# A change to a kernel

A Trainium2 kernel in raw Bass. Each change is traced through the code before it is run; then its result is given, and at the end why.

## The inputs

From the reference program:

~~~python
D_MODEL = 1024
BATCH = 1
SEQ = 1024
DEPTH = 1
SSM_WIDTH = D_MODEL // 2
SSM_GROUP = 16
SSM_GROUPS = SSM_WIDTH // SSM_GROUP
SSM_STATE = 64
N_HEADS = 8
HEAD_DIM = 64
ATTN_WIDTH = N_HEADS * HEAD_DIM
KV_DIM = HEAD_DIM
IDX_HEADS = 4
IDX_DIM = 64
INDEX_TOPK = 256
Q_BLOCK = 128
N_BRANCH = 2
D_FF = -(-8 * D_MODEL // (3 * 256)) * 256
RMS_EPS = 1e-6
DT_MIN = 1e-3
DT_MAX = 1e-1
IN_SIZES = (SSM_WIDTH, ATTN_WIDTH, KV_DIM, KV_DIM, IDX_HEADS * IDX_DIM, IDX_DIM, IDX_HEADS, N_BRANCH * D_MODEL)
IN_COLS = sum(IN_SIZES)
IN_SPLITS = tuple(int(s) for s in np.cumsum(IN_SIZES)[:-1])
DEPTH_2 = 2
SSD_HEAD_DIM = 64
SSD_WIDTH = D_MODEL
SSD_HEADS = SSD_WIDTH // SSD_HEAD_DIM
SSD_GROUPS = 4
SSD_STATE = 128
SSD_CONV = 4
SSD_CHUNK = 128
SSD_CONV_CH = SSD_WIDTH + 2 * SSD_GROUPS * SSD_STATE
DA_QK_DIM = 64
DA_V_DIM = 128
DA_HEADS = D_MODEL // DA_V_DIM
DA_QK_WIDTH = DA_HEADS * 2 * DA_QK_DIM
DA_WIDTH = DA_HEADS * DA_V_DIM
REL_BUCKETS = 32
REL_MAX_DIST = 128
def setup_inputs(seed=0):
    out = dict(first_inputs(seed))
    for name, value in second_inputs(seed + 1).items():
        if name != "x":
            out[name + "_2"] = value
    return out
def setup_inputs(seed=0):
    import zlib
    import numpy as np
    out = dict(_drawn_inputs(seed))
    spreads = {}
    factors = {'norm1_g': 3.127,
     'A_re': 8.0,
     'B_re': 3.105,
     'B_im': 3.172,
     'C_re': 3.15,
     'C_im': 3.205,
     'b_glu': 8.0,
     'q_norm_g': 8.0,
     'k_norm_g': 8.0,
     'idx_k_norm_g': 6.019}
    for name, (base, spread) in spreads.items():
        noise = np.random.default_rng([zlib.crc32(name.encode()), seed]).standard_normal(out[name].shape)
        drawn = base * np.exp(spread * noise) if base else spread * noise
        out[name] = __import__('jax').numpy.asarray(drawn.astype(out[name].dtype))
    for name, factor in factors.items():
        out[name] = (out[name] * factor).astype(out[name].dtype)
    return out
~~~

## The kernel

This version passes the check below. Parts that the changes do not touch are left out, as marked.

~~~python
from contextlib import ExitStack
import numpy as np
import concourse.bass as bass
from concourse import mybir
from concourse.alu_op_type import AluOpType as ALU
F32 = mybir.dt.float32
F32R = mybir.dt.float32r
U32 = mybir.dt.uint32
ACT = mybir.ActivationFunctionType
AX = mybir.AxisListType
P = 128
L = 1024
D = 1024
TT = L // P
# ... lines 15 to 17 left out
DMA = 16
# ... lines 19 to 46 left out
    def sb(self, name, shape, dt=F32, side="left"):
        return self.ctx.enter_context(self.nc.sbuf_tensor(f"{self.tag}_{name}", shape, dt, side=side))
    def ps(self, name, shape, dt=F32):
        return self.ctx.enter_context(self.nc.psum_tensor(f"{self.tag}_{name}", shape, dt))
    def sem(self, name):
        sem = self.signals.enter_context(self.nc.semaphore(f"{self.tag}_{name}"))
        self.numbers.append(sem.num)
        return sem
    def store_sem(self, name):
        return self.nc.alloc_semaphore(f"{self.tag}_{name}")
class Link:
    def __init__(self, eng, sem):
        self.eng, self.sem, self.base, self.n = eng, sem, 0, 0
    def __call__(self, ins):
        self.mark(ins)
        self.wait()
    def mark(self, ins):
        ins.then_inc(self.sem, 1)
        self.n += 1
    def wait(self):
        self.eng.wait_ge(self.sem, self.base + self.n)
    def turn(self, r, per):
        self.start, self.per = self.base + self.n, per
        self.base, self.n = self.start + r * per, 0
    def end(self, turns):
        assert self.n == self.per, (self.n, self.per)
        self.base, self.n = self.start + turns * self.per, 0
# ... lines 74 to 105 left out
    def __init__(self, pl, cols, loads, raw=None):
# ... lines 107 to 109 left out
        assert sum(src.shape[1] for src in loads) == cols
# ... lines 111 to 116 left out
class FirstItems:
    def __init__(self, nc, tag, AT, W, n=2, room=None, shared=None):
        self.n, self.AT, self.W = n, AT, W
# ... lines 120 to 124 left out
            self.sa = [pl.sb(f"sa{i}", [P, 2, NC], F32R, side="right") for i in range(n)]
            self.sw = [pl.sb(f"sw{i}", [P, 2, D], F32R, side="right") for i in range(n)]
# ... lines 127 to 134 left out
    def load(self, eng):
        for i in range(self.n):
            eng.dma_start(self.a[:, i, :], self.AT[i * P:(i + 1) * P, 0:NC]).then_inc(self.loaded[i], DMA)
            eng.dma_start(self.w[:, i, :], self.W[i * P:(i + 1) * P, :]).then_inc(self.loaded[i], DMA)
# ... lines 139 to 151 left out
class FirstTiles:
    def __init__(self, AT, W, place, raw_a, raw_w, flat):
        self.n, self.AT, self.W = len(raw_a), AT, W
# ... lines 155 to 163 left out
    def load(self, eng):
        for i in range(self.n):
            eng.dma_start(self.a[i], self.AT[i * P:(i + 1) * P, 0:NC]).then_inc(self.loaded[i], DMA)
            eng.dma_start(self.w[i], self.W[i * P:(i + 1) * P, 0:NC]).then_inc(self.loaded[i], DMA)
# ... lines 168 to 170 left out
    def load_ahead(self, eng):
        for i, (a, w) in enumerate(self.ahead):
            rows = slice((self.n + i) * P, (self.n + i + 1) * P)
            eng.dma_start(a, self.AT[rows, 0:NC]).then_inc(self.ahead_ld[i], DMA)
            eng.dma_start(w, self.W[rows, 0:NC]).then_inc(self.ahead_ld[i], DMA)
# ... lines 176 to 214 left out
        self.B = {n: pl.sb(f"X_{n}", [P, 2, KH, NC], F32R) for n in ("B22", "T1", "T2")}
# ... lines 216 to 258 left out
def input_norm(nc, tag, x, g, XT, ident, pre, ss, scratch):
    with Place(nc, tag) as pl:
# ... lines 261 to 279 left out
        with nc.Block(no_gpsimd_drain=True) as block:
            @block.sync
            def _(sp):
# ... lines 283 to 288 left out
                ss.load(sp)
# ... lines 290 to 316 left out
            def _(dve):
                def inverse(p):
                    s = slice(p * HT, (p + 1) * HT)
# ... lines 320 to 327 left out
                def lower(p, k):
                    dve.wait_ge(hi, p * KD + k + 1)
                    at = slice(p * NC, (p + 1) * NC)
# ... lines 331 to 349 left out
            def _(pool):
                pl.clear_left(pool)
                for q in range(PARTS):
                    at = slice(q * KQ, (q + 1) * KQ)
# ... lines 354 to 357 left out
S_GROUPS, S_CH, S_N = 32, 16, 64
S_J = S_GROUPS // 2
S_T = 8
S_C = L // S_T
S_W = S_GROUPS * S_CH
S_E, S_CP = 2 * S_J * S_C, 2 * S_J * (S_T + 1) * S_CH
class StateSpace:
    def __init__(self, pl, late, src):
        self.src = src
        self.BC = pl.sb("s_BC", [P, 4, S_J, S_CH])
        self.Bn, self.Cn = self.BC[:, 0:2, :, :], self.BC[:, 2:4, :, :]
        self.cB = late.sb("s_cB", [P, 2, S_J, S_CH], side="right")
        self.wide = late.sb("s_wide", [P, S_CP], side="right")
        self.Wn = late.sb("s_Wn", [P, 2, S_J, S_T, S_CH], side="right")
        self.E = self.wide[:, 0:S_E].rearrange("p (a j c) -> p a j c", a=2, c=S_C)
        self.CP = self.wide[:, :].rearrange("p (a j k q) -> p a j k q", a=2, j=S_J, q=S_CH)
        self.half = S_J * S_C // 2
        self.t = pl.sb("s_t", [P, 2, self.half + S_J * S_CH])
        self.small = pl.sb("s_small", [P, 28, S_J])
# ... lines 377 to 379 left out
        self.PW = pl.sb("s_PW", [P, 2, S_T + 1, S_J])
        self.loaded = pl.sem("s_parameters_loaded")
        self.loads = 2
    def load(self, eng):
        n = 3 * S_J
        eng.dma_start(self.small[:, 0:3, :], self.src[:, 0:n].rearrange("p (a j) -> p a j", a=3)).then_inc(self.loaded, DMA)
        eng.dma_start(self.BC[:, :, :, :], self.src[:, n:].rearrange("p (a j c) -> p a j c", a=4, c=S_CH)).then_inc(self.loaded, DMA)
    def cmul(self, eng, ln, o, a, b, shape, neg=False, at0=0):
# ... lines 388 to 391 left out
        ln.mark(eng.tensor_tensor(u, a[0], b[0], ALU.mult))
        ln(eng.tensor_tensor(v, a[1], b[1], ALU.mult))
        ln(eng.tensor_tensor(o[0], u, v, ALU.subtract))
        ln.mark(eng.tensor_tensor(u, a[0], b[1], ALU.mult))
# ... lines 396 to 400 left out
class HeadRows:
    EARLY, WIDTH = 4, 964
    def __init__(self, place, gains):
        self.gains, self.place = gains, place
        self.raw = place.sb("first_raw", [P, KD, NC], side="right")
        self.stage = place.sb("stage", [P, 4, NC], side="right")
        self.gain = place.sb("gc", [P, 8], side="right")
        flat = self.raw[:, :, :].rearrange("p k n -> p (k n)")
        self.rows = [flat[:, t * self.WIDTH:(t + 1) * self.WIDTH] for t in range(self.EARLY)]
# ... lines 410 to 412 left out
        self.out_st = [place.sem(f"projection_stored{b}") for b in range(4)]
# ... lines 414 to 424 left out
    def wait_stores(self, sp, groups):
        for b in range(4):
            sp.wait_ge(self.out_st[b], groups // 4 * DMA)
        sp.wait_ge(self.cp_st, DMA)
def wide_of(q):
    return q.unsqueeze(2).to_broadcast([P, S_J, S_CH])
def first_projection(nc, tag, XT, segments, pre, ss, kept, head, p1):
    G, B = 8, 4
# ... lines 433 to 438 left out
    at, PW, cB, CP, Wn, E = ss.at, ss.PW, ss.cB, ss.CP, ss.Wn, ss.E
    shape = (P, S_J, S_CH)
    def pw(k):
        return PW[:, 0, k, :], PW[:, 1, k, :]
    with Place(nc, tag) as pl:
        raw, stage, out_st, cp_st = pre.raw, head.stage, head.out_st, head.cp_st
        ws = [pre.ws, pl.sb("ws", [P, 2, KD, NC], F32R)]
        acc = pl.ps("acc", [P, B, NC])
# ... lines 447 to 450 left out
        moved = pl.sem("group_moved")
# ... lines 452 to 459 left out
        with nc.Block(no_gpsimd_drain=True) as block:
            @block.sync
            def _(sp):
# ... lines 463 to 469 left out
                for i in range(N):
                    b = i % B
                    sp.wait_ge(moved, i + 1)
                    (seg, col, width), g = chunks[i // G], i % G
                    sp.dma_start(seg[1][g * P:(g + 1) * P, col:col + width], stage[:, b, :width]).then_inc(out_st[b], DMA)
                    if i == G - 2:
                        sp.wait_ge(e_made, 1)
                        sp.dma_start(kept["E"], ss.wide[:, 0:S_E]).then_inc(e_st, DMA)
                        sp.dma_start(kept["m8"], at["m8"]).then_inc(e_st, DMA)
# ... lines 479 to 484 left out
                    if i == N - 1:
                        sp.wait_ge(cp_made, 1)
                        sp.dma_start(kept["CP"], ss.wide[:, :]).then_inc(cp_st, DMA)
            @block.vector
            def _(dve):
# ... lines 490 to 514 left out
                def rotate(v_, u_):
                    ss.cmul(dve, link, (at[v_[0]], at[v_[1]]), (at[u_[0]], at[u_[1]]), (at[u_[0]], at[u_[1]]), (P, S_J))
                dve.wait_ge(ss.loaded, ss.loads * DMA)
# ... lines 518 to 556 left out
                while n < S_C:
                    f = [at[q].unsqueeze(2).to_broadcast([P, S_J, n]) for q in u_]
                    ss.cmul(dve, link, (E[:, 0, :, n:2 * n], E[:, 1, :, n:2 * n]), (E[:, 0, :, 0:n], E[:, 1, :, 0:n]), f,
                            (P, S_J, n))
# ... lines 561 to 586 left out
                for n in (1, 2, 4):
                    f = [q.unsqueeze(1).to_broadcast([P, n, S_J]) for q in pw(n)]
                    ss.cmul(dve, link, (PW[:, 0, n + 1:2 * n + 1, :], PW[:, 1, n + 1:2 * n + 1, :]),
                            (PW[:, 0, 1:n + 1, :], PW[:, 1, 1:n + 1, :]), f, (P, n, S_J))
                ss.cmul(dve, link, (cB[:, 0, :, :], cB[:, 1, :, :]), (ss.Bn[:, 0, :, :], ss.Bn[:, 1, :, :]),
                        (wide_of(at["cr"]), wide_of(at["ci"])), shape)
                dve.sem_inc(powers, 1)
                dve.wait_ge(e_st, 2 * DMA)
                for k in range(S_T + 1):
                    if k == 1:
                        split_weights(2)
                    ss.cmul(dve, link, (CP[:, 0, :, k, :], CP[:, 1, :, k, :]), (ss.Cn[:, 0, :, :], ss.Cn[:, 1, :, :]),
                            [wide_of(q) for q in pw(k)], shape, neg=True)
                dve.sem_inc(cp_made, 1)
            @block.tensor
            def _(pe):
                for i in range(N):
                    c, g, s = i // G, i % G, i // G % 2
                    width = chunks[c][2]
                    if c and g == 0:
                        pe.wait_ge(split, c)
                    if i >= B:
                        pe.wait_ge(moved, i - B + 1)
                    split_product(pe, acc[:, i % B, :width], lambda p, k: XT[:, p, k, g * P:(g + 1) * P],
                                  lambda p, k: ws[s][:, p, k, :width], range(KD)).then_inc(summed, 1)
            @block.scalar
            def _(act):
                for i in range(N):
# ... lines 615 to 619 left out
                    act.activation(stage[:, b, :width], acc[:, b, :width], seg[3]).then_inc(moved, 1)
# ... lines 621 to 625 left out
            def _(pool):
# ... lines 627 to 630 left out
                for s in range(S_T):
                    ss.cmul(pool, link, (Wn[:, 0, :, s, :], Wn[:, 1, :, s, :]), (cB[:, 0, :, :], cB[:, 1, :, :]),
                            [wide_of(q) for q in pw(S_T - 1 - s)], shape, at0=ss.half)
MADE = ("P5", "P7", "P4", "P6")
REDUCED = ("P1", "P2", "P6", "P5", "P7", "P3", "P4")
INTO = {"P1": (0, 0, 0), "P2": (1, 0, 0), "P6": (0, 0, 1), "P5": (1, 1, 1), "P7": (0, 1, 1), "P3": (1, 0, 1), "P4": (0, 1, 0)}
def reduce_blocks(nc, tag, AT, W, TW, res, out, g, begun, spare, long, short, turns=None, XT=None, pre=None, after=(), sums_stored=(), room=None, banks=None):
    K = W.shape[0]
    KP = K // P // 2
# ... lines 640 to 660 left out
    with Place(nc, tag) as pl:
# ... lines 662 to 680 left out
        acc = pl.ps("acc", [P, 2, HT, NC]) if banks is None else banks[:, :, :].rearrange("p (b t) n -> p b t n", b=2)
        def bank(k):
            return acc[:, 1 - k // HT, k % HT, :]
# ... lines 684 to 698 left out
        out_st = pl.store_sem("out_stored")
# ... lines 700 to 725 left out
        def wait_loaded(eng, j):
            eng.wait_ge(item_ld[(j - F0) % R], sum(loads[j % R if j % R >= F0 else j % R + R:j + 1:R]) * DMA)
# ... lines 728 to 739 left out
        with nc.Block(no_gpsimd_drain=True) as block:
# ... lines 741 to 822 left out
            def _(act):
                def square(n, t, cols, row, wait):
                    act.wait_ge(added, wait)
# ... lines 826 to 875 left out
            def _(dve):
                def add(name, t):
                    b, late, right = INTO[name]
                    part = y[:, late * HT + t, right * NC:(right + 1) * NC]
                    if t == 0 and name in ("P1", "P6", "P5", "P4"):
                        wait_loaded(dve, part_of[late, right])
# ... lines 882 to 884 left out
                    dve.tensor_tensor(part, acc[:, b, t, :], part, ALU.add).then_inc(added, 1)
# ... lines 886 to 979 left out
def reduce_tokens_seven(nc, tag, AT, W, res, out, g, begun, turns, X7, W_next, merged):
    K = W.shape[0]
# ... lines 982 to 985 left out
    with Place(nc, tag) as pl:
# ... lines 987 to 991 left out
        acc = pl.ps("acc", [P, HT, 2, NC])
# ... lines 993 to 1006 left out
        out_st = [pl.store_sem(f"out_stored{q}") for q in range(2)]
# ... lines 1008 to 1013 left out
        late = pl.sem("second_half_moved")
# ... lines 1015 to 1032 left out
        with nc.Block(no_gpsimd_drain=True) as block:
            @block.sync
            def _(sp):
# ... lines 1036 to 1039 left out
                for i in range(F0, N):
# ... lines 1041 to 1045 left out
                    sp.dma_start(w[:, s, :], W[k * P:(k + 1) * P, :]).then_inc(ld[s], DMA)
# ... lines 1047 to 1084 left out
            def _(act):
# ... lines 1086 to 1098 left out
                def move_late(i):
                    k = LATE[i]
                    act.wait_ge(turned, KD + i + 1)
                    act.activation(feature(1, k), tokens(pT[:, k, :]), ACT.Copy, scale=gc[:, k:k + 1]).then_inc(late, 1)
# ... lines 1103 to 1136 left out
            def _(dve):
# ... lines 1138 to 1185 left out
                for j in range(KH):
                    r11, r12, r22 = feature(0, j), feature(1, j), feature(1, j + KH)
                    dve.wait_ge(late, 2 * j + 2)
# ... lines 1189 to 1221 left out
def swiglu_up(nc, tag, X7, Wg, Wu, hT, begun, outputs):
# ... lines 1223 to 1230 left out
    with Place(nc, tag) as pl:
# ... lines 1232 to 1239 left out
        acc = pl.ps("acc", [P, 2, 3, NC])
# ... lines 1241 to 1260 left out
        out_st = [pl.store_sem(f"out_stored{s}") for s in range(2)]
# ... lines 1262 to 1275 left out
        with nc.Block(no_gpsimd_drain=True) as block:
            @block.sync
            def _(sp):
                def load_blocks(b):
                    W, _, k = blocks[b]
# ... lines 1281 to 1283 left out
                    for q in range(2):
                        sp.dma_start(room[b % 2][:, 2 * q:2 * q + 2, :].rearrange("p a n -> p (a n)"),
                                     W[(q * KP + k) * P:(q * KP + k + 1) * P, :]).then_inc(b_ld[b % 2], DMA)
# ... lines 1287 to 1339 left out
            def _(act):
# ... lines 1341 to 1359 left out
                def keep_first(c):
# ... lines 1361 to 1363 left out
                    act.activation(p1[:, :], acc[:, c % 2, 0, :], ACT.Copy).then_inc(p1_kept, 1)
# ... lines 1365 to 1400 left out
            def _(dve):
# ... lines 1402 to 1405 left out
                def sum_first(c):
# ... lines 1407 to 1409 left out
                    dve.tensor_tensor(gate0[:, :], acc[:, c % 2, 1, :], p1[:, :], ALU.add).then_inc(gate0_in, 1)
# ... lines 1411 to 1497 left out
def merge_branches(nc, tag, ysT, yaT, Ws, Wa, gT, mT, begun, first_raw, ahead, heads_stored):
    KS = 4
    G = 2 * KD
    with Place(nc, tag) as pl:
# ... lines 1502 to 1507 left out
        acc = pl.ps("acc", [P, 4, 2, NC])
# ... lines 1509 to 1516 left out
        out_st = [pl.store_sem(f"out_stored{s}") for s in range(2)]
        src = [(t, x, b, k) for b in range(2) for k in range(KS) for t, x in (((ysT, yaT)[b], y), ((Ws, Wa)[b], w))]
        with nc.Block(no_gpsimd_drain=True) as block:
# ... lines 1520 to 1541 left out
            def _(pe):
                def branch(i, b):
                    n, h, s = i // 2, i % 2, i % 4
                    return split_product(pe, acc[:, s, b, :], lambda p, k: w[:, b, p, k, n * P:(n + 1) * P],
                                         lambda p, k: y[:, b, p, k, h * NC:(h + 1) * NC], range(KS))
                for b in range(2):
                    for k in range(KS):
                        pe.wait_ge(split, 2 * (b * KS + k + 1))
                        for i in range(4):
                            n, h = i // 2, i % 2
                            mm = split_product(pe, acc[:, i, b, :], lambda p, _: w[:, b, p, k, n * P:(n + 1) * P],
# ... lines 1553 to 1561 left out
            def _(dve):
# ... lines 1563 to 1568 left out
                for i in range(G):
# ... lines 1570 to 1574 left out
                    dve.tensor_tensor(part[:, s, :, :], acc[:, i % 4, :, :], g[:, s, :, :], ALU.mult).then_inc(gated, 1)
# ... lines 1576 to 1603 left out
UNSEEN = -1e37
def mask_at(qb):
    return P * (qb * (qb + 1) // 2)
def sparse_prepare(nc, tag, p1, head, F, V, wi, ident, ss, kept):
# ... lines 1608 to 1613 stand in the diff
        xs = pl.sb("xs", [P, 2, 8, P])
# ... lines 1615 to 1624 stand in the diff
        copied = pl.sem("raw_columns_copied")
        kept_v = pl.sem("values_copied")
        inv = pl.sem("inverse_ready")
        scaled = pl.sem("rows_scaled")
# ... lines 1629 to 1632 left out
        made = pl.sem("scan_group_made")
        moved = pl.sem("scan_group_moved")
        out_st = [pl.sem(f"scan_stored{b}") for b in range(B)]
        with nc.Block(no_gpsimd_drain=True) as block:
# ... lines 1637 to 1656 stand in the diff
                pool.memset(V[:, :, A_D:2 * A_D], 1.0).then_inc(ones, 1)
                pool.wait_ge(ones, 1)
                for t in range(TT):
                    s = t % 2
                    pool.wait_ge(ld[t], DMA)
                    if t >= 2:
                        pool.wait_ge(turned, t - 1)
                    pool.tensor_copy(xs[:, s, 5:7, :], row[t][:, QI0 - Q0:KI0 - Q0].rearrange("p (a b) -> p a b", b=P)).then_inc(copied, 1)
# ... lines 1665 to 1670 stand in the diff
                def squares(t):
                    s = t % 2
                    act.wait_ge(ld[t], DMA)
# ... lines 1674 to 1677 left out
                        last = act.activation(sq[:, s, q0:q0 + n, :], v, ACT.Square)
                    last.then_inc(squared, 1)
                def root_of(t):
# ... lines 1681 to 1694 stand in the diff
                        act.wait_ge(head.g_ld, 12 * DMA)
                    for k in range(ON_ACT):
                        last = act.activation(F[:, k, t * P:(t + 1) * P], pT[:, t % 2, k, :], ACT.Copy, scale=gc[:, k:k + 1])
                    last.then_inc(stored_act, 1)
                squares(0)
                squares(1)
                root_of(0)
                root_of(1)
# ... lines 1703 to 1710 stand in the diff
            @block.vector
            def _(dve):
                link = Link(dve, chain)
# ... lines 1714 to 1742 left out
                    if t + 2 < TT:
                        mean_of(t + 2)
                    features(t)
# ... lines 1746 to 1766 stand in the diff
                    if t >= 2:
                        pe.wait_ge(stored, t - 1)
                        pe.wait_ge(stored_act, t - 1)
                    for k in range(8):
# ... lines 1771 to 1778 stand in the diff
    width = [(qb + 1) * P for qb in range(TOPK // P, TT)]
    bits = [1 << (SEARCH_BITS - 1 - i) for i in range(SEARCH_BITS)]
    plus = [1 << 31 if a else 0 for a in by_act]
# ... lines 1782 to 1784 left out
def masks_and_gates(nc, tag, F, wi, M, XT, Wg, gT, constants, w, following):
    FIRST = TOPK // P
    CW, G, B = 2 * P, 4, 4
# ... lines 1788 to 1793 left out
    start = [sum(width[:b]) for b in range(NB)]
# ... lines 1795 to 1799 left out
    with Place(nc, tag) as pl:
        rel = pl.sb("rel", [P, I_H, L])
        score = pl.sb("score", [P, sum(width)])
# ... lines 1803 to 1806 left out
        stage = pl.sb("stage", [P, B, NC])
        acc = pl.ps("acc", [P, 2, 2, NC])
# ... lines 1809 to 1831 left out
        moved = pl.sem("group_moved")
        out_st = [pl.store_sem(f"out_stored{b}") for b in range(B)]
# ... lines 1834 to 1841 left out
        with nc.Block(no_gpsimd_drain=True) as block:
            @block.sync
            def _(sp):
# ... lines 1845 to 1849 left out
                for c in range(chunks):
                    for g in range(G):
# ... lines 1852 to 1855 left out
                        sp.wait_ge(moved, i + 1)
                        sp.dma_start(gT[c * CW + (g // 2) * P:c * CW + (g // 2 + 1) * P, (g % 2) * NC:(g % 2 + 1) * NC],
                                     stage[:, i % B, :]).then_inc(out_st[i % B], DMA)
# ... lines 1859 to 1867 left out
            def _(pe):
# ... lines 1869 to 1879 left out
                for c in range(chunks):
                    s = c % 2
                    pe.wait_ge(split, KD * (c + 1))
                    for g in range(G):
                        i, m, h = c * G + g, g // 2, g % 2
                        if i >= B:
                            pe.wait_ge(moved, i - B + 1)
# ... lines 1887 to 1889 left out
            def _(act):
                def evict(i):
# ... lines 1892 to 1894 left out
                    act.activation(stage[:, i % B, :], g_acc[:, i % B, :], ACT.Sigmoid).then_inc(moved, 1)
# ... lines 1896 to 1929 left out
            def _(dve):
                link = Link(dve, chain)
                link(dve.memset(word[:, :, :], 0))
                for b in range(NB):
                    for h in range(I_H):
# ... lines 1935 to 1938 left out
                        else:
                            dve.wait_ge(used, b * I_H + h)
                            ins = dve.scalar_tensor_tensor(out, rel[:, h, 0:width[b]], one, out, ALU.mult, ALU.add)
# ... lines 1942 to 1944 left out
                for i in range(ROUNDS):
# ... lines 1946 to 1953 left out
                    link.wait()
# ... lines 1955 to 1963 left out
                def count_above(some):
# ... lines 1965 to 1967 left out
                    link.wait()
# ... lines 1969 to 1978 left out
                link.wait()
# ... lines 1980 to 2044 left out
def attend_and_scan(nc, tag, F, V, M, ident, yT, p1, prm, kept, ysT, W_ssm, ahead, gates_stored, begun):
# ... lines 2046 to 2065 left out
    with Place(nc, tag) as pl:
        X = pl.sb("X", [P, 2, 2, L], F32R)
        K = pl.sb("K", [P, 2, L], F32R)
        S = pl.sb("S", [P, 3, L])
        E = pl.sb("E", [P, 2, L])
# ... lines 2071 to 2078 left out
        acc = pl.ps("acc", [P, 4, P])
# ... lines 2080 to 2095 left out
        CP = s_wide[:, :].rearrange("p (e a j n) -> p a e j n", e=2, a=2, n=P)
# ... lines 2097 to 2108 left out
        moved = pl.sem("exp_moved")
# ... lines 2110 to 2113 left out
        out_st = [pl.store_sem(f"out_stored{q}") for q in range(2)]
# ... lines 2115 to 2148 left out
        with nc.Block(no_gpsimd_drain=True) as block:
            @block.sync
            def _(sp):
                for stored, value in gates_stored:
                    sp.wait_ge(stored, value)
                sp.dma_start(WT, kept["WT"].rearrange("p (a j n) -> p a j n", a=2, n=P)).then_inc(wt_ld, DMA)
# ... lines 2155 to 2158 left out
                for s in range(S_T):
                    sp.dma_start(MTa[s * S_CH:(s + 1) * S_CH, :, s * S_CH:P],
                                 kept["K"][:, 0:S_GROUPS // 2, 0:P - s * S_CH]).then_inc(mta_ld, DMA)
# ... lines 2162 to 2171 left out
                for s in range(S_T):
                    for a in range(2):
                        g = S_GROUPS // 2 + a * S_GROUPS // 4
                        sp.dma_start(MTb[s * S_CH:(s + 1) * S_CH, a, :, s * S_CH:P],
                                     kept["K"][:, g:g + S_GROUPS // 4, 0:P - s * S_CH]).then_inc(mtb_ld, DMA)
# ... lines 2177 to 2190 left out
            def _(pool):
                pl.clear_left(pool)
                pool.wait_ge(uc_ld, DMA)
                for f in range(4):
                    pool.tensor_copy(ug[:, 8 * f:8 * f + 8, :, :],
                                     uc[:, :, f * P:(f + 1) * P].rearrange("c s (g q) -> c g s q", q=S_CH)).then_inc(regrouped, 1)
# ... lines 2197 to 2257 left out
            def _(pe):
# ... lines 2259 to 2279 left out
                def turn(n):
                    qb, a = n % N // 2, n % 2
                    pe.wait_ge(expd, n + 1)
                    if n:
                        pe.wait_ge(moved, n)
# ... lines 2285 to 2287 left out
                def values(q):
                    qb = q % TT
                    pe.wait_ge(moved, 2 * q + 2)
# ... lines 2291 to 2315 left out
                def sum_outputs(k):
                    bank = bank_at(SUM_OUT + k)
                    wait_empty(pe, bank_no[SUM_OUT + k], SUM_OUT + k)
                    if k == 0:
                        pe.wait_ge(scanned, 1)
                        pe.wait_ge(cp_ld[0], 4 * DMA)
                        pe.wait_ge(mta_ld, S_T * DMA)
                    if k == 4:
                        pe.wait_ge(scanned, 2)
                        pe.wait_ge(mtb_ld, 2 * S_T * DMA)
# ... lines 2326 to 2339 left out
                def mix_outputs(i):
                    n, h = i // 2, i % 2
                    if i == 0:
                        pe.wait_ge(y_moved, S_T)
# ... lines 2344 to 2375 left out
            def _(dve):
# ... lines 2377 to 2394 left out
                def scan_states():
# ... lines 2396 to 2436 left out
                    link.wait()
# ... lines 2438 to 2445 left out
                    link.wait()
# ... lines 2447 to 2459 left out
                    link.wait()
                    dve.sem_inc(scanned, 1)
                def add_output(k):
                    dve.wait_ge(out_sum, k + 1)
                    if k == 0:
                        dve.wait_ge(skipped, S_T)
                    yv = uc[:, :, (k // 2) * P:(k // 2 + 1) * P].rearrange("c s (j a q) -> c a j s q", a=2, q=S_CH)[:, k % 2]
                    dve.tensor_tensor(yv, bank_at(SUM_OUT + k).rearrange("c g (s q) -> c g s q", q=S_CH), yv, ALU.add).then_inc(out_add, 1)
# ... lines 2468 to 2478 left out
                def lower_half(half):
                    cols = slice(half * NC, (half + 1) * NC)
                    dve.wait_ge(k_hi, half + 1)
                    dve.tensor_tensor(K[:, 1, cols], F[:, 4, cols], K[:, 0, cols].bitcast(F32), ALU.subtract).then_inc(k_split, 1)
# ... lines 2483 to 2522 left out
            def _(act):
# ... lines 2524 to 2541 left out
                def move(n):
                    q, qb, a = n // 2, n % N // 2, n % 2
                    act.wait_ge(turned, n + 1)
                    if q >= 2:
                        act.wait_ge(summed, q - 1)
                    act.activation(ET[:, q % 2, 0:qb + 1, a, :], pE[:, 0:qb + 1, :], ACT.Copy).then_inc(moved, 1)
# ... lines 2548 to 2623 left out
def even_inputs(nc, tag, XT, pre, rest, Wx, Wqk, qkT, Wdt, cw, cb, ident, bcT, xbt, rel_bias, one_hot, skew, far, lam, lam_src, mixer):
    G, B = 8, 4
# ... lines 2626 to 2638 left out
    with Place(nc, tag) as pl:
        w = [pre.raw, pl.sb("w", [P, KD, NC])]
        ws = [pre.ws, pl.sb("ws", [P, 2, KD, NC], F32R)]
        stage = pl.sb("stage", [P, B, NC])
# ... lines 2643 to 2675 left out
        rows = bank[:, 6:8, :]
# ... lines 2677 to 2681 left out
        moved = pl.sem("group_moved")
        out_st = [pl.store_sem(f"out_stored{b}") for b in range(B)]
# ... lines 2684 to 2690 left out
        kept = pl.sem("tokens_moved")
# ... lines 2692 to 2726 left out
        PARTS_AT = {"C11": 0, "C22": 1, "C21": 2, "C12": 3}
# ... lines 2728 to 2745 left out
        with nc.Block(no_gpsimd_drain=True) as block:
# ... lines 2747 to 2976 left out
            def _(dve):
# ... lines 2978 to 3017 left out
                def convolve(q):
# ... lines 3019 to 3022 left out
                    for k in range(1, CONV):
                        ins = dve.scalar_tensor_tensor(y[:, s, :], xs[:, k:k + L], kw[:, k, m:m + 1], y[:, s, :], ALU.mult, ALU.add)
# ... lines 3025 to 3109 left out
            def _(pool):
# ... lines 3111 to 3135 left out
                def store_parts(c, which):
                    W, col = pairs_of[c]
                    b, n, up, late = PARTS_AT[which], part_no(c, which), which[1] == "2", which[2] == "2"
# ... lines 3139 to 3145 left out
                for i in range(NA):
                    W, dst, func, col = chunks[i // G]
# ... lines 3148 to 3183 left out
        self.tri, self.ones = (pl.sb(n, [P, P], side="right") for n in ("tri", "ones"))
        self.hidden, self.unit = (pl.sb(n, [P, P], F32R, side="right") for n in ("hidden", "unit"))
# ... lines 3186 to 3218 left out
        link = self.link = Link(dve, self.chain)
# ... lines 3220 to 3295 left out
def ssd_mixer(nc, tag, mixer, attention, xbt, bcT, z, norm_w, ident, yT, even_stored):
# ... lines 3297 to 3299 left out
    with Place(nc, tag) as pl:
# ... lines 3301 to 3345 left out
        out_st = [pl.store_sem(f"out_stored{s}") for s in range(2)]
# ... lines 3347 to 3351 left out
        with nc.Block(no_gpsimd_drain=True) as block:
# ... lines 3353 to 3498 left out
            def _(act):
# ... lines 3500 to 3515 left out
                def move(c, h):
                    if c >= 2 and h == 0:
                        act.wait_ge(out_st[c % 2], c // 2 * DMA)
                    act.wait_ge(tr, 2 * c + h + 1)
                    act.activation(YT[:, c % 2, 4 * h:4 * h + 4, :], pT[:, :, :], ACT.Copy).then_inc(ev, 1)
# ... lines 3521 to 3608 left out
def diff_attend(nc, tag, start, far, lam, subln, ident, flip, yT, begun, banks, features_stored):
    N = 2 * TT
    WEIGHT_STEP = 3
    with Place(nc, tag) as pl:
# ... lines 3613 to 3616 left out
        B = pl.sb("B", [P, 2, L])
        S = pl.sb("S", [P, 2, 2, L])
        E = pl.sb("E", [P, 2, 2, L])
        W = pl.sb("W", [P, 2, L])
# ... lines 3621 to 3645 left out
        moved = pl.sem("moved")
        summed = pl.sem("values_summed")
        kept = pl.sem("output_kept")
# ... lines 3649 to 3657 left out
        out_st = pl.store_sem("out_stored")
# ... lines 3659 to 3663 left out
        with nc.Block(no_gpsimd_drain=True) as block:
# ... lines 3665 to 3845 left out
            def _(act):
# ... lines 3847 to 3869 left out
                def move(h, qb):
                    m = h * TT + qb
                    act.wait_ge(turned, m + 3)
                    act.wait_ge(summed, m + 1)
                    act.activation(ET[:, qb % 2, 0:qb + 1, :], pE[:, 0:qb + 1, :], ACT.Copy).then_inc(moved, 1)
# ... lines 3875 to 3934 left out
def odd_recurrence(nc, tag, XT, W, lower, masks, norm_w, ident, yT, pre, begun, KE, banks):
# ... lines 3936 to 3958 left out
        A, B, Cs, Pn = kind(n)
# ... lines 3960 to 3965 left out
    with Place(nc, tag) as pl:
# ... lines 3967 to 3975 left out
        G = pl.sb("G", [P, 2, C, R_D])
# ... lines 3977 to 3987 left out
        acc, pA, pO = banks[:, 0:2, :], banks[:, 2:4, :], banks[:, 5:7, :]
# ... lines 3989 to 3999 left out
        moved = pl.sem("group_moved")
# ... lines 4001 to 4025 left out
        out_st = pl.store_sem("out_stored")
# ... lines 4027 to 4042 left out
        with nc.Block(no_gpsimd_drain=True) as block:
            @block.sync
            def _(sp):
                def load(o):
                    what, h = head_of(o)
# ... lines 4048 to 4078 left out
            def _(pe):
                def group(g):
                    o, q = g // 4, g % 4
                    s, what = o % 2, head_of(o)[0]
# ... lines 4083 to 4248 left out
            def _(act):
# ... lines 4250 to 4252 left out
                def evict(g):
                    o, q = g // 4, g % 4
                    what, h = head_of(o)
# ... lines 4256 to 4272 left out
                def move(key, dst):
                    k = turns[key]
                    act.wait_ge(tr, k + 1)
                    if key[0] == "O":
                        act.activation(dst[:, 0::2, :], pK[:, 0::2, :], ACT.Copy, scale=nw[:, :])
                        act.activation(dst[:, 1::2, ::-1], pK[:, 1::2, :], ACT.Copy, scale=nw[:, :]).then_inc(tm, 1)
                    else:
                        act.activation(dst, pK[:, :, :], ACT.Copy).then_inc(tm, 1)
# ... lines 4281 to 4396 left out
def build_program(nc, a, out):
# ... lines 4398 to 4400 left out
    kept = {"E": scratch("scan_decays", P, S_E), "m8": scratch("scan_radius", P, S_J), "CP": scratch("scan_out", P, S_CP),
# ... lines 4402 to 4413 left out
    with ExitStack() as ctx:
# ... lines 4415 to 4418 left out
        with ExitStack() as first:
            XT = first.enter_context(nc.sbuf_tensor("l0_XT", [P, 2, KD, L], F32R, side="right"))
            late = Place(nc, "l0s").__enter__()
            head = HeadRows(late, (a["q_norm_g"][0], a["k_norm_g"][0], a["idx_k_norm_g"][0]))
            with Place(nc, "l0w") as pw:
                pre = FirstChunk(pw, NC, [w[:, NC:2 * NC]], head.raw)
                ss = StateSpace(pw, late, a["s_parameters"])
# ... lines 4426 to 4495 left out
        banks = ctx.enter_context(nc.psum_tensor("banks", [P, 8, NC], F32))
# ... lines 4497 to 4527 left out
    rows = [arrays.pop(n).reshape(S_J, P).T for n in ("A_re", "A_im")]
# ... lines 4529 to 4543 left out
~~~

## The check

Each version is built for the chip and then run in the instruction-level simulator with its race detector on. The run must end, and the outputs must be finite and agree with the reference within bounds. A version can fail by a data race, a semaphore race, a deadlock, NaN or inf, wrong values, a read of memory that it has not written, or a refusal by the build. The simulator fills memory that was never written with NaN and refuses most reads of bytes that still belong to an earlier tile.

## Change 1, to the kernel above

~~~diff
--- before.py
+++ after.py
@@ -1608,6 +1608,10 @@
     NH = A_H + 2
     B = 4
     ON_ACT = 4
+    groups = [("W", 0), ("W", 1), ("W", 2), ("K", 0), ("W", 3), ("W", 4), ("K", 1), ("W", 5), ("K", 2), ("W", 6), ("K", 3), ("W", 7)]
+    groups_at = [(0, 1), (2,), (3, 4), (5,), (6, 7), (8,), (9, 10), (11,)]
+    def stores_on(i):
+        return sum(2 if groups[k][0] == "K" else 1 for k in range(i) if k % B == i % B)
     with Place(nc, tag) as pl:
         late_rows = pl.sb("row", [P, TT - head.EARLY, head.WIDTH])
         head.rows += [late_rows[:, i, :] for i in range(TT - head.EARLY)]
@@ -1615,10 +1619,13 @@
         sq = pl.sb("sq", [P, 2, NH, A_D])
         st = pl.sb("st", [P, 2, 4, NH])
         stage = pl.sb("stage", [P, B, NC])
+        both = pl.sb("both", [P, 2, S_J, 2, S_CH])
         pT = pl.ps("pT", [P, 2, 8, P])
         acc = pl.ps("acc", [P, B, NC])
         row, ld, gc = head.rows, head.ld, head.gain
         ones = pl.sem("ones_ready")
+        blank = pl.sem("products_side_zeroed")
+        sided = pl.sem("products_side_made")
         squared = pl.sem("squared")
         mean = pl.sem("mean_ready")
         root = pl.sem("root_ready")
@@ -1637,20 +1644,22 @@
             @block.sync
             def _(sp):
                 def store(i):
-                    n, b = i // 2, i % B
+                    (what, n), b = groups[i], i % B
                     sp.wait_ge(moved, i + 1)
-                    if i % 2 == 0:
+                    if what == "W":
                         sp.dma_start(kept["WT"][:, n * NC:(n + 1) * NC], stage[:, b, :]).then_inc(out_st[b], DMA)
-                    else:
-                        g = 8 * (n // 2) + n % 2
-                        sp.dma_start(kept["K"][:, g:g + 7:2, :], stage[0:S_CH, b, :].rearrange("p (g m) -> p g m", m=P)).then_inc(out_st[b], DMA)
+                        return
+                    for a in range(2):
+                        g = 8 * n + a
+                        sp.dma_start(kept["K"][:, g:g + 7:2, :], stage[a * S_CH:(a + 1) * S_CH, b, :].rearrange("p (g m) -> p g m", m=P)
+                                     ).then_inc(out_st[b], DMA)
                 for t in range(head.EARLY, TT):
                     head.load_row(sp, p1, t)
-                for i in range(2 * TT):
+                for i in range(len(groups)):
                     store(i)
                 head.wait_stores(sp, 3 * TT)
                 for b in range(B):
-                    sp.wait_ge(out_st[b], 2 * TT // B * DMA)
+                    sp.wait_ge(out_st[b], stores_on(len(groups) + b) * DMA)
             @block.gpsimd
             def _(pool):
                 pl.clear_left(pool)
@@ -1665,6 +1674,13 @@
                     pool.tensor_copy(V[:, t:t + 1, 0:A_D], row[t][:, V0 - Q0:QI0 - Q0].unsqueeze(1))
                     pool.tensor_scalar(wi[:, t, :], row[t][:, WI0 - Q0:WI0 - Q0 + I_H], I_H ** -0.5 * A_D ** -0.5, None,
                                        ALU.mult).then_inc(kept_v, 1)
+                    if t == 0:
+                        pool.memset(both[:, :, :, :, :], 0.0).then_inc(blank, 1)
+                        pool.wait_ge(blank, 1)
+                        for a in range(2):
+                            rows = slice(a * S_N, (a + 1) * S_N)
+                            pool.tensor_copy(both[rows, :, :, a, :], ss.cB[rows, :, :, :]).then_inc(sided, 1)
+                        pool.wait_ge(sided, 2)
                 pool.wait_ge(kept_v, TT)
             @block.scalar
             def _(act):
@@ -1681,14 +1697,11 @@
                     act.wait_ge(mean, t + 1)
                     act.activation(st[:, t % 2, 2, :], st[:, t % 2, 1, :], ACT.Sqrt).then_inc(root, 1)
                 def move(i):
-                    b = i % B
+                    b, rows = i % B, slice(0, P if groups[i][0] == "W" else 2 * S_CH)
                     act.wait_ge(made, i + 1)
                     if i >= B:
-                        act.wait_ge(out_st[b], i // B * DMA)
-                    if i % 2 == 0:
-                        act.activation(stage[:, b, :], acc[:, b, :], ACT.Copy).then_inc(moved, 1)
-                    else:
-                        act.activation(stage[0:S_CH, b, :], acc[0:S_CH, b, :], ACT.Copy).then_inc(moved, 1)
+                        act.wait_ge(out_st[b], stores_on(i) * DMA)
+                    act.activation(stage[rows, b, :], acc[rows, b, :], ACT.Copy).then_inc(moved, 1)
                 def features(t):
                     act.wait_ge(turned, t + 1)
                     if t == 0:
@@ -1703,8 +1716,8 @@
                 for t in range(TT):
                     if t + 2 < TT:
                         squares(t + 2)
-                    move(2 * t)
-                    move(2 * t + 1)
+                    for i in groups_at[t]:
+                        move(i)
                     features(t)
                     if t + 2 < TT:
                         root_of(t + 2)
@@ -1746,21 +1759,23 @@
             @block.tensor
             def _(pe):
                 def scan_group(i):
-                    n, b = i // 2, i % B
+                    (what, n), b = groups[i], i % B
                     if i >= B:
                         pe.wait_ge(moved, i - B + 1)
+                    if groups[i] == ("K", 0):
+                        pe.wait_ge(sided, 2)
                     for q in range(4):
-                        if i % 2 == 0:
+                        if what == "W":
                             mm = pe.transpose(acc[:, b, q * P:(q + 1) * P],
                                               ss.Wn[:, n // 4, (n % 4) * 4 + q, :, :].rearrange("p s q -> p (s q)"), ident[:, :])
                             continue
-                        j, rows = 4 * (n // 2) + q, slice((n % 2) * S_N, (n % 2 + 1) * S_N)
+                        j = 4 * n + q
                         for c in range(2):
-                            mm = pe.matmul(acc[0:S_CH, b, q * P:(q + 1) * P], ss.cB[rows, c, j, :], ss.CP[rows, c, j, 0:S_T, :],
-                                           start=c == 0, stop=c == 1)
+                            mm = pe.matmul(acc[0:2 * S_CH, b, q * P:(q + 1) * P], both[:, c, j, :, :].rearrange("p a q -> p (a q)"),
+                                           ss.CP[:, c, j, 0:S_T, :], start=c == 0, stop=c == 1)
                     mm.then_inc(made, 1)
-                scan_group(0)
-                scan_group(1)
+                for i in groups_at[0]:
+                    scan_group(i)
                 for t in range(TT):
                     pe.wait_ge(scaled, t + 1)
                     pe.wait_ge(copied, t + 1)
@@ -1771,8 +1786,8 @@
                         last = pe.transpose(pT[:, t % 2, k, :], xs[:, t % 2, k, :], ident[:, :])
                     last.then_inc(turned, 1)
                     if t + 1 < TT:
-                        scan_group(2 * t + 2)
-                        scan_group(2 * t + 3)
+                        for i in groups_at[t + 1]:
+                            scan_group(i)
 SEARCH_BITS = 31
 def search_constants():
     by_act = [qb >= TT - 2 for qb in range(TOPK // P, TT)]
~~~

### Trace

1. The diff in order:
   - `groups` (12 entries), `groups_at` (8 tuples) and `stores_on` replace the 16-group alternation.
   - New SBUF tile `both` [P,2,16,2,16] and semaphores `blank` and `sided`.
   - SP `store`: a "K" group issues two DMAs from `stage` rows 0:16 and 16:32. The loop covers 12 groups, and the final waits change.
   - Pool, at t == 0: memset of `both`, wait, two copies from `ss.cB`, wait.
   - ACT `move`: rows 0:P or 0:32, wait `stores_on(i) * DMA`, loop over `groups_at[t]`.
   - PE `scan_group`: K matmul over 128 partitions into `acc[0:32]`, wait on `sided`, loops over `groups_at`.

2. Does `groups_at` list every group once, in order? (0,1),(2),(3,4),(5),(6,7),(8),(9,10),(11) gives 0..11. PE, ACT and SP all follow that order, so `made`, `moved` and `store(i)` count the same sequence. "W" entries carry n = 0..7 and "K" entries n = 0..3, which covers all 8 and 4.

3. Are the K indices the same product as before? Old: `g = 8 * (n // 2) + n % 2` and `j = 4 * (n // 2) + q` for n in 0..7. New: `g = 8 * n + a`, `j = 4 * n + q`, a in 0..1. Column block q of half a is group 8n+a+2q = 2j+a in both. At n = 3, a = 1 the slice is 25:32:2, which is 25, 27, 29, 31, inside 32 groups.

4. Is the widened contraction equal in value? The stationary operand is `both[:, c, j, :, :]`, 128 partitions by 32 columns. Partitions 0:64 hold `cB` in columns 0:16 and zero in 16:32; partitions 64:128 the reverse. The product's rows 0:16 therefore contract only partitions 0:64 of `CP`, and rows 16:32 only 64:128. The other half adds 0 times `CP`, and `CP` holds finite products stored earlier. Stage rows a*16:(a+1)*16 then go to groups 8n+a. Values match.

5. Who writes `both` before PE reads it? The memset covers all 128 partitions, then `blank` reaches 1 and `pool.wait_ge(blank, 1)` holds the copies. The Trainium skill's GPSIMD page warns that consecutive Pool instructions are not a barrier between cores; this wait supplies the order. The copies write disjoint partitions, each adding 1 to `sided`. PE's first "K" is index 3, i.e. ("K", 0), where `pe.wait_ge(sided, 2)` sits; value 2 needs both copies. Later K groups follow on the same queue. Pool writes `both` nowhere else.

6. Who writes `ss.cB` before Pool reads it? DVE in `first_projection` by `ss.cmul(dve, link, (cB...` followed by `dve.sem_inc(powers, 1)`, in an earlier block; Pool itself then reads `cB` there for `Wn`. `CP` was finished by DVE and the old PE code in this block read the same bytes. All operands are SBUF, so Pool is legal. The copy's destination has strides 512, 32, 1 over c, j, q, three free dims on dim-0 partitions, in range.

7. Is the matmul legal? Output `acc[0:32, b, q*P:(q+1)*P]` starts at partition 0 and is 512 bytes in one 2 KiB bank. Moving operand `CP[:, c, j, 0:8, :]` is 8*16 = 128 contiguous columns. "p a q -> p (a q)" is contiguous at 32 elements.

8. Can `start=c == 0` at q = 1 spoil q = 0? The first flag clears the written-bits of the bank in quadrant 0, not the data, and q = 0 has already had c = 0 and c = 1. Each pair closes before the next opens, so no partial sum is lost.

9. Stage reuse. Banks by index: 0 has {0 W, 4 W, 8 K}, 1 has {1 W, 5 W, 9 W}, 2 has {2 W, 6 K, 10 K}, 3 has {3 K, 7 W, 11 W}. `stores_on(4)` = 1, wait 16. `stores_on(7)` = 2, wait 32, both K0 DMAs. `stores_on(10)` = 1+2 = 3, wait 48. `stores_on(11)` = 2+1 = 3, wait 48. Each equals all DMAs issued so far on that semaphore.

10. Could two DMAs sharing a semaphore satisfy a wait early? The skill's DMA page warns of that for a partial count. Here every wait asks for the full total of what was issued, and the next store on the bank needs `moved`, which follows that wait. No later increment can fill the count.

11. Final waits: `stores_on(12 + b)`. For b = 3 the range is k < 15, and the filter `k % B == i % B` admits only 3, 7, 11; k = 12..14 leave residues 0..2, so `groups[12]` is never indexed. Totals are 4, 3, 5, 4 DMAs, waits 64, 48, 80, 64. Sum 16, equal to 8 W + 4*2 K.

12. PSUM reuse. `scan_group(4)` waits `moved` 1, i=9 waits 6, i=11 waits 8. Bank i%4 was last moved as group i-4, counted i-3. Correct at each. `made` rides on the last matmul, and ACT reads only after `made` i+1. ACT reads `acc[0:32]` for K, all written; W transposes fill all 128 rows.

13. Can the new waits close a cycle? Pool's t = 0 part waits `ld[0]`, `blank` and `sided`, nothing from PE. PE at the end of t = 1 waits for `sided`, already independent. For i=9,10 (t = 6) PE needs `moved` 7, from `move(6)` in ACT's t = 4 turn, before `features(4)`. For i=11, `move(7)` is also at t = 4. ACT at `move(10)` waits for store 6, which SP issues after `moved` 7. At t = 0, `move(0)`, `move(1)` need groups PE issues before any `scaled` wait. No cycle appears. `pool.wait_ge(kept_v, TT)` still counts 8.

14. Space: `both` adds 2*16*2*16*4 = 4096 bytes per partition on the left. Printed tiles nearby are `late_rows` 15424, `xs` 8192, `sq` 5120, `st` 320, `stage` 8192. `XT` 65536 and the right-side `wide` 18432, `Wn` 16384, `raw` 16384, `head.stage` 8192, `cB` 2048 may also be live. The shape of `F` and the caller's lifetimes are left out, so the total cannot be formed. PSUM stays at 4 banks for `pT` and 4 for `acc`.

15. Name clashes: `rows` in Pool is local and separate from `row`; in `move` it is local too. The trimmed `return` after the W store skips only the K loop.

16. The riskiest new access is PE's read of `both`, closed by `pe.wait_ge(sided, 2)` with Pool's `blank` wait behind it; the widened store count is closed by `stores_on`. Only the unformed space total remains open. The forecast is a pass.

Verdict before the run: it passes the check (chance of passing: 83 in 100).

### Result

The version passed the check. It also gave the right result on a Trainium2 chip.

## Why change 1 passed

A near version was refused by the build:

~~~text
AssertionError: ran out of SBUF while allocating tensor l0_norm_xin (dt.float32[128, 8, 1024]); need 32768B, have 31168B (base=67072, top=98240)
  line 4551, in kernel: build_program(nc, aps, out)
  line 4435, in build_program: input_norm(nc, "l0_norm", a["x"][0], a["norm1_g"][0], XT, ident, pre, ss, head.stage)
  line 261, in input_norm: xin = pl.sb("xin", [P, TT, D])
  line 48, in sb: return self.ctx.enter_context(self.nc.sbuf_tensor(f"{self.tag}_{name}", shape, dt, side=side))
~~~

From that version to this one (the hunks that bear on the fault; 5 others are left out):

~~~diff
--- before.py
+++ after.py
@@ -368,5 +368,4 @@
         self.Bn, self.Cn = self.BC[:, 0:2, :, :], self.BC[:, 2:4, :, :]
         self.cB = late.sb("s_cB", [P, 2, S_J, S_CH], side="right")
-        self.both = late.sb("s_both", [P, 2, S_J, 2, S_CH], side="right")
         self.wide = late.sb("s_wide", [P, S_CP], side="right")
         self.Wn = late.sb("s_Wn", [P, 2, S_J, S_T, S_CH], side="right")
@@ -1626,8 +1620,11 @@
         st = pl.sb("st", [P, 2, 4, NH])
         stage = pl.sb("stage", [P, B, NC])
+        both = pl.sb("both", [P, 2, S_J, 2, S_CH])
         pT = pl.ps("pT", [P, 2, 8, P])
         acc = pl.ps("acc", [P, B, NC])
         row, ld, gc = head.rows, head.ld, head.gain
         ones = pl.sem("ones_ready")
+        blank = pl.sem("products_side_zeroed")
+        sided = pl.sem("products_side_made")
         squared = pl.sem("squared")
         mean = pl.sem("mean_ready")
~~~

The easiest place to break was not the arithmetic but where the 4096-byte tile lives. The near version held it in `late` as `self.both = late.sb("s_both", [P, 2, S_J, 2, S_CH], side="right")`. `build_program` opens `late` and builds `StateSpace` before `input_norm` runs, so those bytes were already taken when `xin` was allocated. The message gives the rule: `xin` needs 32768 B, and top 98240 minus base 67072 leaves 31168 B, short by 1600 B.

The tile holds 2·16·2·16 floats, 4096 B per partition. Without it the gap would be 35264 B, which fits `xin` with 2496 B over (computed, not printed). This version allocates it as `both = pl.sb("both", [P, 2, S_J, 2, S_CH])` inside `sparse_prepare`, so it is absent during `input_norm`.

In this version the writers are local too. `pool.wait_ge(blank, 1)` orders the zeros before the two copies, and `pe.wait_ge(sided, 2)` at ("K", 0) holds the first matmul that reads the tile. The store counts follow the issued DMAs: 4, 3, 5 and 4 per bank, awaited as 64, 48, 80 and 64.

The trace in hindsight. Steps 5, 9 and 11 decided the forecast: both copies precede the first read, and each store wait asks for every DMA issued on its semaphore. The recount agrees, 16 DMAs in all. Step 14 left the space total open because the shape of `F` and the callers' lifetimes are left out; the passing build settles that it fits. That step looked only at room beside `sparse_prepare`'s tiles and did not note that a tile in `late` would also burden `input_norm`, which is where the near version failed. Step 4's finite `CP` rests partly on left-out lines, and the pass agrees with it.

To carry over. When a change adds an SBUF tile, check which phases run while its owner is open, not only the phase that uses it: 4096 B held in `late` left an earlier phase 1600 B short.
